# A change to a kernel

A Trainium2 kernel in raw Bass. Each change is traced through the code before it is run; then its result is given, and at the end why.

## The inputs

From the reference program:

~~~python
D_MODEL = 2048
BATCH = 1
SEQ = 512
DEPTH = 1
GRID_W = 64
CTX_LEN = 256
HEAD_DIM = 128
A_Q_HEADS = 6
A_KV_HEADS = 2
B_Q_HEADS = 6
B_KV_HEADS = 2
CONV_CH = D_MODEL - (A_Q_HEADS + B_Q_HEADS) * HEAD_DIM
CONV_WIDTH = 3
WINDOW = 128
Q_BLOCK = 128
ROPE_BASE = 10000.0
ROPE_PAIRS = HEAD_DIM // 4
NORM_EPS = 1e-6
NEG_INF = -1e30
ATTN_SCALE = HEAD_DIM ** -0.5
FFN_HIDDEN = ((8 * D_MODEL + 3 * 256 - 1) // (3 * 256)) * 256
KV_W_A = A_KV_HEADS * HEAD_DIM
KV_W_B = B_KV_HEADS * HEAD_DIM
OFF_AK = 0
OFF_AV = OFF_AK + KV_W_A
OFF_BK = OFF_AV + KV_W_A
OFF_BV = OFF_BK + KV_W_B
KV_COLS = OFF_BV + KV_W_B
OFF_AQ = KV_COLS
OFF_BQ = OFF_AQ + A_Q_HEADS * HEAD_DIM
OFF_CONV = OFF_BQ + B_Q_HEADS * HEAD_DIM
IN_COLS = OFF_CONV + 3 * CONV_CH
N_MOD = 6
kernel_name = "hybrid_parallel_groups_dit_block"
_drawn_inputs = setup_inputs
def setup_inputs(seed: int = 0) -> dict:
    key = jax.random.key(seed)
    ks = jax.random.split(key, 20)
    f32 = jnp.float32
    D, F, L = D_MODEL, FFN_HIDDEN, DEPTH
    def nrm(k, shape, scale):
        return jax.random.normal(k, shape, f32) * scale
    return {
        "x": nrm(ks[0], (BATCH, SEQ, D), 1.0),
        "c": nrm(ks[1], (BATCH, D), 1.0),
        "ctx": nrm(ks[2], (BATCH, CTX_LEN, D), 1.0),
        "c_ctx": nrm(ks[3], (D,), 1.0),
        "w_ada": nrm(ks[4], (L, D, N_MOD * D), D ** -0.5),
        "b_ada": nrm(ks[5], (L, N_MOD * D), 0.01),
        "g_mix_pre": 1.0 + nrm(ks[6], (L, D), 0.02),
        "g_mix_post": 1.0 + nrm(ks[7], (L, D), 0.02),
        "g_ffn_pre": 1.0 + nrm(ks[8], (L, D), 0.02),
        "g_ffn_post": 1.0 + nrm(ks[9], (L, D), 0.02),
        "w_in": nrm(ks[10], (L, D, IN_COLS), D ** -0.5),
        "q_norm": 1.0 + nrm(ks[11], (L, HEAD_DIM), 0.02),
        "k_norm": 1.0 + nrm(ks[12], (L, HEAD_DIM), 0.02),
        "sink": nrm(ks[13], (L, B_Q_HEADS), 1.0),
        "conv_w": nrm(ks[14], (L, CONV_WIDTH, CONV_CH), CONV_WIDTH ** -0.5),
        "w_out": nrm(ks[15], (L, D, D), D ** -0.5),
        "w_gate": nrm(ks[16], (L, D, F), D ** -0.5),
        "w_up": nrm(ks[17], (L, D, F), D ** -0.5),
        "w_down": nrm(ks[18], (L, F, D), F ** -0.5),
    }
def setup_inputs(seed=0):
    import zlib
    import numpy as np
    out = dict(_drawn_inputs(seed))
    spreads = {}
    factors = {'b_ada': 3.278,
     'g_mix_pre': 3.392,
     'g_mix_post': 4.75,
     'g_ffn_pre': 4.723,
     'g_ffn_post': 58.927,
     'q_norm': 35.022,
     'k_norm': 102.883,
     'sink': 8.0}
    for name, (base, spread) in spreads.items():
        noise = np.random.default_rng([zlib.crc32(name.encode()), seed]).standard_normal(out[name].shape)
        drawn = base * np.exp(spread * noise) if base else spread * noise
        out[name] = __import__('jax').numpy.asarray(drawn.astype(out[name].dtype))
    for name, factor in factors.items():
        out[name] = (out[name] * factor).astype(out[name].dtype)
    return out
~~~

## The kernel

This version passes the check below. Parts that the changes do not touch are left out, as marked.

~~~python
from contextlib import ExitStack
import concourse.bass as bass
from concourse import mybir
ALU = mybir.AluOpType
ACT = mybir.ActivationFunctionType
AX = mybir.AxisListType
F32 = mybir.dt.float32
F32R = mybir.dt.float32r
P = 128
D = 2048
KC = D // P
SEQ = 512
CTX = 256
TOK = SEQ + CTX
NQB = SEQ // P
HEADS = 12
A_HEADS = 6
GROUP = 3
# ... lines 19 to 21 left out
SCALE = float(P) ** -0.5
UCOLS = 256
UCH = 4
UNIT = UCH * UCOLS
RING = 4
# ... lines 27 to 30 left out
IN_JOBS = KV_JOBS + CONV_JOBS + Q_JOBS
# ... lines 32 to 34 left out
U_IN = ADA0_UNITS
U_OUT = U_IN + 4 * IN_JOBS
# ... lines 37 to 41 left out
ADA_ITEM = 4
LAG = 2
OUT_ORDER = (0, 3, 1, 2)
BASE = 16512
R_H = BASE
R_C = R_H + 65536
R_QKV = R_C + 32768
# ... lines 49 to 53 left out
def slot_in(u):
    v = u - U_IN
    return v % 2, ADA0_UNITS // 4 + v // 2 + 1
# ... lines 57 to 66 left out
def key_window(i):
    h, n = divmod(i, NQB)
    if h < A_HEADS:
        return 0, SEQ
    lo, hi = max(n - 1, 0), min(n + 2, NQB)
    return P * lo, P * (hi - lo)
def hybrid_block(nc, a, out):
# ... lines 74 to 76 left out
    def sem(name):
        return ctx.enter_context(nc.semaphore(name))
    with ctx:
        PS = ctx.enter_context(nc.psum_tensor("PS", [P, 8, 512], F32))
        psf = PS[:, :, :].rearrange("p b n -> p (b n)")
# ... lines 82 to 84 left out
        hhi = sb("hhi", [P, KC, SEQ], R_H, F32R)
# ... lines 86 to 91 left out
        qraw = sb("qraw", [P, 2, SEQ], R_C)
        qsq = sb("qsq", [P, 2, SEQ], R_C + 4096)
        qsw = sb("qsw", [P, 2, SEQ], R_C + 8192)
        gpre = sb("gpre", [P, 4, SEQ], R_C + 12288)
        gpost = sb("gpost", [P, 4, SEQ], R_C)
        zpad = sb("zpad", [P, 4, SEQ + 2], R_C + 20480)
        pt = sb("pt", [P, 2, 6, SEQ], R_C)
        prob = [sb(f"prob{n}", [P, TOK], R_C + 24576 + 3072 * n) for n in range(2)]
        ytok = sb("ytok", [P, NQB, D], R_C)
        xT = sb("xT", [P, KC, TOK], R_QKV)
        qT = sb("qT", [P, HEADS, SEQ], R_QKV)
        kT = sb("kT", [P, 4, TOK], R_QKV + 24576)
        vv = sb("vv", [P, 6, 512], R_QKV + 36864)
        ktmp = sb("ktmp", [P, 8, TOK], R_QKV)
        xtok2 = sb("xtok2", [P, NQB, D], R_QKV)
        grow = sb("grow", [P, D], R_QKV + 32768)
        h2t = sb("h2t", [P, 3, SEQ], R_QKV + 32768)
        diag = sb("diag", [P, KC, P], R_QKV + 40960)
        facc = sb("facc", [P, KC, SEQ], R_QKV)
# ... lines 111 to 119 left out
        def small(name, shape, dt=F32):
            n = 4
            for s in shape[1:]:
                n *= s
            t = sb(name, shape, at[0], dt)
            at[0] += (n + 31) // 32 * 32
            return t
        ident = small("ident", [P, P])
        ones = small("ones", [P, P])
        prob.append(sb("prob2", [P, TOK], at[0]))
        cosT = small("cosT", [P, SEQ])
        sinT = small("sinT", [P, SEQ])
        maskl = small("maskl", [P, P])
        maskr = small("maskr", [P, P])
        colA = small("colA", [P, 128])
        colB = small("colB", [P, 80])
        sil = small("sil", [P, 32])
# ... lines 137 to 142 stand in the diff
        qss = small("qss", [P, 4, 24])
        yss = small("yss", [P, NQB, OUT_JOBS])
        tss = small("tss", [P, 3, 4, NQB])
        ysq = small("ysq", [P, UCOLS])
        sinkc = small("sinkc", [P, A_HEADS])
        mx = small("mx", [P, 48])
        nb = small("nb", [P, 48])
        rsum = small("rsum", [P, 48])
        rinv = small("rinv", [P, 48])
        esink = small("esink", [P, 48])
# ... lines 153 to 181 left out
        unit_used = sem("unit_used")
# ... lines 183 to 185 left out
        x_turned = sem("x_turned")
        x_kept = sem("x_kept")
        row_kept = sem("row_kept")
        row_turned = sem("row_turned")
        mods = sem("mods")
        h_t = sem("h_t")
        h_hi = sem("h_hi")
# ... lines 193 to 198 stand in the diff
        ksq = sem("ksq")
        kstat = sem("kstat")
        kswap = sem("kswap")
        kdone = sem("kdone")
        qswap = sem("qswap")
        qsq_made = sem("qsq_made")
        qsum = sem("qsum")
        qdone = sem("qdone")
        zdone = sem("zdone")
        conv_y = sem("conv_y")
        dchain = sem("dchain")
        s_done = sem("s_done")
        nb_done = sem("nb_done")
        p_done = sem("p_done")
# ... lines 213 to 220 stand in the diff
        g_diag = sem("g_diag")
        g_row = sem("g_row")
        g_kept = sem("g_kept")
        y_sq = sem("y_sq")
        y_gated = sem("y_gated")
        x1_done = sem("x1_done")
        x1_sq = sem("x1_sq")
# ... lines 228 to 250 left out
        def _(sp):
            def w_load(slot, src):
                sp.dma_start(stage[:, slot, :].rearrange("p (k n) -> p k n", k=UCH), src).then_inc(stage_in[slot], 16)
            for b in range(4):
                for k in range(KC):
# ... lines 256 to 272 left out
            with sp.Fori(0, OUT_JOBS) as j:
                for q in range(4):
                    k = UCH * OUT_ORDER[q]
                    src = v_out[:, k:k + UCH, bass.ds(j * UCOLS, UCOLS)]
                    sp.wait_ge(lo_ready, U_OUT - 1 + q + 4 * j)
# ... lines 278 to 297 left out
            sp.wait_ge(stored, 16 * NQB)
        @block.gpsimd
        def _(pool):
# ... lines 301 to 312 left out
            pool.wait_ge(x1_done, NQB)
            nc.gpsimd.memset(facc[:, :, :].rearrange("p c n -> p (c n)"), 0.0).then_inc(facc_zero, 1)
        @block.scalar
        def _(act):
            def copy_(dst, src):
                return nc.scalar.activation(dst, src, ACT.Copy)
            def split_hi(u, slot, count):
                act.wait_ge(stage_in[slot], 16 * count)
                act.wait_ge(unit_used, u - RING + 1)
                copy_(whi[:, u % RING, :], stage[:, slot, :]).then_inc(hi_ready, 1)
            def sqrt_(use, dst, src):
                act.wait_ge(rms, RSQRT_STEPS * use + 1)
                nc.scalar.activation(dst, src, ACT.Sqrt).then_inc(rms, 1)
            ld = lambda dst, src: act.dma_start(dst, src).then_inc(const_in, 16)
# ... lines 327 to 343 left out
            for t in range(6):
                src = a["x"][P * t:P * t + P, :] if t < 4 else a["ctx"][P * (t - 4):P * (t - 4) + P, :]
                act.dma_start(xtok[:, t, :], src).then_inc(x_in[t], 16)
            act.dma_start(maskl[:], a["mask_left"]).then_inc(mask_in, 16)
            act.dma_start(maskr[:], a["mask_right"]).then_inc(mask_in, 16)
            act.wait_ge(cols_ready, 1)
            nc.scalar.activation(sil[:], cA, ACT.Silu).then_inc(silu_ready, 1)
            def keep_row(b):
                act.wait_ge(unit_used, 16 * b + 16)
                if b:
                    act.wait_ge(row_turned, b)
                copy_(row4[:, :], psf[0:4, 1024 * (b % 2):1024 * (b % 2) + 1024]).then_inc(row_kept, 1)
            def keep_x(g):
                t, c = g // 4, g % 4
                act.wait_ge(x_turned, g + 1)
                copy_(xT[:, 4 * c:4 * c + 4, P * t:P * t + P],
                      PS[:, 4 + g % 2, :].rearrange("p (c n) -> p c n", c=4)).then_inc(x_kept, 1)
            for u in range(ADA0_UNITS):
                act.wait_ge(stage_in[u % RING], 16 * (u // RING + 1))
                if u >= RING:
                    act.wait_ge(unit_used, u - RING + 1)
                copy_(whi[:, u % RING, :], stage[:, u % RING, :]).then_inc(hi_ready, 1)
# ... lines 366 to 379 left out
            for u in range(U_IN, U_IN + 4):
                split_hi(u, *slot_in(u))
            act.wait_ge(x_turned, 24)
            for j in range(KC):
                act.wait_ge(h_t, 2 * j + 1)
                copy_(hhi[:, j, :], xT[:, j, 0:SEQ]).then_inc(h_hi, 1)
                act.wait_ge(h_t, 2 * j + 2)
# ... lines 387 to 394 stand in the diff
                    act.wait_ge(kdone, 2)
                else:
                    act.wait_ge(h_lo, 2 * KC)
                copy_(ktmp[:, 0, 0:SEQ], PS[:, 0, :]).then_inc(bank_act, 1)
                copy_(ktmp[:, 0:2, SEQ:TOK], PS[:, 2, :].rearrange("p (s n) -> p s n", s=2)).then_inc(bank_act, 1)
                act.wait_ge(bank_act, 4 * b + 2)
                swap(ktmp[:, 7, 0:SEQ], ktmp[:, 0, 0:SEQ], kswap)
# ... lines 402 to 405 left out
            def k_swap_second(b):
                act.wait_ge(bank_dve, 2 * b + 1)
                act.wait_ge(kdone, 2 * b + 1)
                swap(ktmp[:, 7, 0:SEQ], ktmp[:, 1, 0:SEQ], kswap)
            def v_job(b):
                act.wait_ge(unit_used, U_IN + 8 * b + 8)
                for t in (0, 4):
                    copy_(vv[:, t:t + 2, UCOLS * b:UCOLS * b + UCOLS],
                          PS[:, 3 + t // 2, :].rearrange("p (t n) -> p t n", t=2)).then_inc(bank_act, 1)
            def conv_job(j):
                act.wait_ge(unit_used, U_C + 4 * j + 4)
                if j == 4:
                    act.wait_ge(zdone, 2)
                for s in range(2):
                    c = 2 * (j % 2) + s
                    dst = (gpre[:, c, :], gpost[:, c, :], zpad[:, c, 1:SEQ + 1])[j // 2]
                    copy_(dst, PS[:, 2 * (j % 3) + s, :]).then_inc(bank_act, 1)
            def q_job(j):
                act.wait_ge(unit_used, U_Q + 4 * j + 4)
                if j == 0:
                    act.wait_ge(kdone, 4)
                    act.wait_ge(conv_y, 4)
                else:
                    act.wait_ge(qdone, 2 * j)
# ... lines 430 to 437 stand in the diff
                    for s in range(2):
                        nc.scalar.activation(qsq[:, s, :], qraw[:, s, :], ACT.Square).then_inc(qsq_made, 1)
            for u in range(U_IN + 4, U_OUT + 4):
                e = u - 3
                if e == U_IN + 4:
                    k_job(0)
                if e == U_IN + 6:
# ... lines 445 to 455 left out
                    v_job(1)
                if e > U_C and (e - U_C) % 4 == 0:
                    j = (e - U_C) // 4 - 1
                    if j < CONV_JOBS:
                        conv_job(j)
                    else:
# ... lines 462 to 472 stand in the diff
                lo, w = key_window(i)
                act.wait_ge(nb_done, i + 1)
                if i == 2:
                    act.wait_ge(qdone, HEADS)
                if i >= 3:
                    act.wait_ge(pt_turned, i - 2)
                sc = qss[:, 3, i:i + 1] if h < A_HEADS else SCALE
                nc.scalar.activation(prob[i % 3][:, 512 - w:TOK], psf[:, s0 + 512 - w:s0 + TOK], ACT.Exp,
                                     bias=nb[:, i:i + 1], scale=sc, accum_out=rsum[:, i:i + 1]).then_inc(p_done, 1)
                if h >= A_HEADS:
                    nc.scalar.activation(esink[:, i:i + 1], sinkc[:, h - A_HEADS:h - A_HEADS + 1], ACT.Exp,
                                         bias=nb[:, i:i + 1]).then_inc(es_done, 1)
            def keep_pt(i):
                h, n = divmod(i, NQB)
                lo, w = key_window(i)
                act.wait_ge(pt_turned, i + 1)
                if i == NQB:
# ... lines 490 to 497 stand in the diff
            for i in range(4 * HEADS + LAG):
                if i < 4 * HEADS:
# ... lines 500 to 507 stand in the diff
            def y_squares(j):
                for t in range(NQB):
                    act.wait_ge(bank_dve, 4 + 2 * j + t // 2 + 1)
                    if j or t:
                        act.wait_ge(y_sq, NQB * j + t)
                    nc.scalar.activation(ysq[:], ytok[:, t, UCOLS * j:UCOLS * j + UCOLS], ACT.Square,
                                         accum_out=yss[:, t, j:j + 1]).then_inc(y_sq, 1)
            def keep_gate_row(c):
                act.wait_ge(g_row, c + 1)
                copy_(grow[:, 512 * c:512 * c + 512], PS[:, 6 + c % 2, :]).then_inc(g_kept, 1)
            for u in range(U_OUT + 4, U_FFN + 4):
                e = u - 3
                if u < U_FFN:
                    split_hi(u, *slot_in(u))
                else:
                    act.wait_ge(stage_in[u - U_FFN], 16 * (ffn_fills(u - U_FFN) + 1))
                    act.wait_ge(unit_used, e)
                    copy_(whi[:, u % RING, :], stage[:, u - U_FFN, :]).then_inc(hi_ready, 1)
                if e in (U_OUT + 3, U_OUT + 4):
                    keep_gate_row(2 * (e - U_OUT - 3))
                    keep_gate_row(2 * (e - U_OUT - 3) + 1)
                if (e - U_OUT) % 4 == 0:
                    y_squares((e - U_OUT) // 4 - 1)
            sqrt_(4, tss[:, 0, 2, :], tss[:, 0, 1, :])
            for t in range(NQB):
# ... lines 533 to 538 left out
            for j in range(KC):
# ... lines 540 to 545 left out
                copy_(hhi[:, j, :], h2t[:, j % 3, :]).then_inc(h2_hi, 1)
            def squares(d):
                act.wait_ge(unit_used, U_END - 8)
# ... lines 549 to 556 left out
            def keep_f(c):
                act.wait_ge(f_turned, c + 1)
                for t in range(2):
                    copy_(facc_tok[:, c, t, :], PS[:, 4 + t, :]).then_inc(f_kept_act, 1)
            def ffn(g, last):
                for r in range(GROUP_UNITS):
                    def silu(half):
                        act.wait_ge(unit_used, U_FFN + 1 + r + GROUP_UNITS * g)
# ... lines 565 to 567 left out
                    def upper(half):
                        for s in range(2):
                            act.wait_ge(hid_done, 4 * g + 2 * half + s + 1)
                            copy_(hidhi[:, 2 * half + s, :], sg[:, s, :]).then_inc(hid_hi, 1)
# ... lines 572 to 575 left out
                    if last and r >= 16:
# ... lines 577 to 579 left out
                    if not (last and r >= GROUP_UNITS - RING):
                        act.wait_ge(stage_in[r % RING], 16 * (ffn_fills(r % RING) + r // RING + 2) + 96 * g)
                        act.wait_ge(unit_used, U_FFN + 1 + r + GROUP_UNITS * g)
                        copy_(whi[:, r % RING, :], stage[:, r % RING, :]).then_inc(hi_ready, 1)
            with act.Fori(0, GROUPS - 1) as g:
                ffn(g, False)
            ffn(GROUPS - 1, True)
            sqrt_(6, tss[:, 2, 2, :], tss[:, 2, 1, :])
# ... lines 588 to 597 stand in the diff
                                        ALU.subtract).then_inc(lo_ready, 1)
            def rsqrt_head(use, dst, sums, n):
                nc.vector.tensor_scalar(dst, sums, 1.0 / n, EPS, ALU.mult, ALU.add).then_inc(rms, 1)
            def rsqrt_tail(use, mean, root, tmp):
                n = RSQRT_STEPS * use + 2
                steps = (
                    lambda: nc.vector.reciprocal(root, root),
                    lambda: nc.vector.tensor_tensor(tmp, root, root, ALU.mult),
                    lambda: nc.vector.tensor_tensor(tmp, tmp, mean, ALU.mult),
                    lambda: nc.vector.tensor_scalar(tmp, tmp, -0.5, 1.5, ALU.mult, ALU.add),
# ... lines 608 to 626 left out
            for u in range(ADA0_UNITS):
                split_lo(u, u % RING)
# ... lines 629 to 642 left out
            nc.vector.tensor_tensor(modc[:, 0:32], msum[:, :, 0], bA[:, 0:32], ALU.add).then_inc(mods, 1)
            nc.vector.tensor_tensor(modx[:, :], msum[:, :, 1], bA[:, 0:32], ALU.add).then_inc(mods, 1)
# ... lines 645 to 651 left out
            def h_full(j):
                nc.vector.tensor_scalar(xT[:, j, 0:SEQ], xT[:, j, 0:SEQ], gain[:, 0, j:j + 1], modc[:, j:j + 1],
                                        ALU.mult, ALU.add).then_inc(h_t, 1)
                nc.vector.tensor_scalar(xT[:, j, SEQ:TOK], xT[:, j, SEQ:TOK], gain[:, 1, j:j + 1],
                                        modx[:, j:j + 1], ALU.mult, ALU.add).then_inc(h_t, 1)
# ... lines 657 to 670 left out
            def ada_step():
# ... lines 672 to 682 left out
                else:
                    nc.vector.scalar_tensor_tensor(acc[:], w, sil[:, k:k + 1], acc[:], ALU.mult, ALU.add)\
                        .then_inc(ada_used, 1)
            def mod_block(b, sums=PS[:, 6, 0:8]):
                dve.wait_ge(ada_sum, b + 1)
                nc.vector.tensor_tensor(modc[:, 32 + 8 * b:40 + 8 * b], sums,
                                        bA[:, 32 + 8 * b:40 + 8 * b], ALU.add).then_inc(mod_add, 1)
            def k_job(b):
                dve.wait_ge(unit_used, U_IN + 8 * b + 4)
                nc.vector.tensor_copy(ktmp[:, 1, 0:SEQ], PS[:, 1, :]).then_inc(bank_dve, 1)
            def k_mean(s):
                dve.wait_ge(kstat, s + 1)
                rsqrt_head(1 + s, ktmp[:, 4, :], psf[:, 3072:3072 + TOK], P)
            def k_finish(b, s):
                raw, part, res = ktmp[:, s, :], ktmp[:, 7, 0:SEQ], kT[:, 2 * b + s, :]
                dve.wait_ge(bank_dve, 2 * b + 1)
                dve.wait_ge(bank_act, 4 * b + 2)
                if b == 0:
# ... lines 701 to 703 left out
                    link(nc.vector.scalar_tensor_tensor(part, part, kgs, sinT[:], ALU.mult, ALU.mult))
                    link(nc.vector.scalar_tensor_tensor(t[:, 0:SEQ], raw[:, 0:SEQ], kg, cosT[:], ALU.mult, ALU.mult))
                    link(nc.vector.tensor_scalar(t[:, SEQ:TOK], raw[:, SEQ:TOK], kg, None, ALU.mult))
                    link(nc.vector.tensor_tensor(t[:, 0:SEQ], t[:, 0:SEQ], part, ALU.add))
                    nc.vector.tensor_tensor(res, t, ktmp[:, 5, :], ALU.mult).then_inc(kdone, 1)
                else:
                    dve.wait_ge(kswap, 64 * (s + 3))
                    link(nc.vector.tensor_tensor(part, part, sinT[:], ALU.mult))
                    link(nc.vector.tensor_tensor(res[:, 0:SEQ], raw[:, 0:SEQ], cosT[:], ALU.mult))
                    link(nc.vector.tensor_copy(res[:, SEQ:TOK], raw[:, SEQ:TOK]))
                    nc.vector.tensor_tensor(res[:, 0:SEQ], res[:, 0:SEQ], part, ALU.add).then_inc(kdone, 1)
            def v_job(b):
                dve.wait_ge(unit_used, U_IN + 8 * b + 8)
                nc.vector.tensor_copy(vv[:, 2:4, UCOLS * b:UCOLS * b + UCOLS],
                                      PS[:, 4, :].rearrange("p (t n) -> p t n", t=2)).then_inc(bank_dve, 1)
            def q_finish(j, heads=(0, 1)):
# ... lines 720 to 726 stand in the diff
                        link(nc.vector.scalar_tensor_tensor(res, raw, qg, cosT[:], ALU.mult, ALU.mult))
                    else:
                        link(nc.vector.tensor_tensor(part, part, sinT[:], ALU.mult))
                        link(nc.vector.tensor_tensor(res, raw, cosT[:], ALU.mult))
                    nc.vector.tensor_tensor(res, res, part, ALU.add).then_inc(qdone, 1)
            def z_job(j):
                for s in range(2):
# ... lines 734 to 736 left out
                    nc.vector.tensor_tensor(z, z, gpre[:, c, :], ALU.mult).then_inc(zdone, 1)
            def conv(c):
                dve.wait_ge(zdone, 3 + c)
                y = gpre[:, c, :]
                link(nc.vector.tensor_scalar(y, zpad[:, c, 0:SEQ], tap(0, c), None, ALU.mult))
                link(nc.vector.scalar_tensor_tensor(y, zpad[:, c, 1:SEQ + 1], tap(1, c), y, ALU.mult, ALU.add))
                link(nc.vector.scalar_tensor_tensor(y, zpad[:, c, 2:SEQ + 2], tap(2, c), y, ALU.mult, ALU.add))
                nc.vector.tensor_tensor(y, y, gpost[:, c, :], ALU.mult).then_inc(conv_y, 1)
            for u in range(U_IN + 4, U_OUT + 4):
# ... lines 746 to 765 left out
                if e == U_C:
                    dve.wait_ge(unit_used, U_C)
# ... lines 768 to 771 left out
                if e == U_Q + 15:
                    dve.wait_ge(qsum, 3)
                    rsqrt_head(3, qss[:, 0, :], PS[:, 7, 0:24], P)
                if e == U_Q + 18:
                    rsqrt_tail(3, qss[:, 0, :], qss[:, 1, :], qss[:, 2, :])
                    link(nc.vector.tensor_scalar(qss[:, 3, :], qss[:, 1, :], SCALE, None, ALU.mult))
# ... lines 778 to 783 left out
                if e == U_C + 24:
                    z_job(5)
                if e == U_C + 25:
                    conv(2)
                if e == U_C + 26:
                    conv(3)
                for _ in range(ada_steps(u)):
# ... lines 791 to 836 stand in the diff
                    .then_inc(o_lo, 1)
            def keep_conv_lo(c):
                dve.wait_ge(o_hi, c + 1)
# ... lines 840 to 864 stand in the diff
                nc.vector.tensor_tensor(gain[:, 2, :], modc[:, 32:48], g_mix_post, ALU.mult).then_inc(mods, 1)
                dve.wait_ge(mods, 5)
                for k in range(KC):
                    ins = nc.vector.tensor_scalar(diag[:, k, :], ident[:], gain[:, 2, k:k + 1], None, ALU.mult)
                    if k % 4 == 3:
                        ins.then_inc(g_diag, 1)
            def y_job(j):
                dve.wait_ge(unit_used, U_OUT + 4 * j + 4)
# ... lines 873 to 876 left out
            def y_gate(j):
                dve.wait_ge(y_sq, NQB * j + NQB)
                dve.wait_ge(g_kept, j // 2 + 1)
                y = ytok[:, :, UCOLS * j:UCOLS * j + UCOLS]
                g = grow[:, UCOLS * j:UCOLS * j + UCOLS].unsqueeze(1).broadcast_to([P, NQB, UCOLS])
                nc.vector.tensor_tensor(y, y, g, ALU.mult).then_inc(y_gated, 1)
            gate_diag()
            for u in range(U_OUT + 4, U_FFN + 4):
                e = u - 3
                if (e - U_OUT) % 4 == 0:
                    y_job((e - U_OUT) // 4 - 1)
                if (e - U_OUT) % 4 == 2 and e > U_OUT + 4:
                    y_gate((e - U_OUT) // 4 - 1)
                for _ in range(ada_steps(u)):
                    ada_step()
                if u == U_OUT + 29:
                    mod_block(7)
                split_lo(u, slot_in(u)[0] if u < U_FFN else u - U_FFN)
            dve.wait_ge(mod_add, 8)
            nc.vector.scalar_tensor_tensor(gain[:, 3, :], modc[:, 64:80], 1.0, g_ffn_pre, ALU.add, ALU.mult)\
# ... lines 897 to 903 left out
            dve.wait_ge(x2_in, 16 * NQB)
            for t in range(NQB):
                nc.vector.scalar_tensor_tensor(ytok[:, t, :], ytok[:, t, :], tss[:, 0, 2, t:t + 1], xtok2[:, t, :],
                                               ALU.mult, ALU.add).then_inc(x1_done, 1)
            dve.wait_ge(x1_sq, NQB)
# ... lines 909 to 932 left out
            def ffn(g, last):
                for r in range(GROUP_UNITS):
                    if r in (7, 15):
                        half = r // 8
                        dve.wait_ge(unit_used, U_FFN + 1 + r + GROUP_UNITS * g)
# ... lines 938 to 946 left out
                    if r >= 16:
                        d = r - 16
                        dve.wait_ge(unit_used, U_FFN + 1 + r + GROUP_UNITS * g)
# ... lines 950 to 971 left out
            for t in range(NQB):
                r1 = tss[:, 2, 2, t:t + 1]
                x1 = ytok[:, t, :]
                nc.vector.scalar_tensor_tensor(otok[:, t, 0:1536].rearrange("p (c n) -> p c n", c=3),
                                               facc_tok[:, 0:3, t, :], r1,
                                               x1[:, 0:1536].rearrange("p (c n) -> p c n", c=3),
                                               ALU.mult, ALU.add).then_inc(o_made, 1)
                nc.vector.scalar_tensor_tensor(otok[:, t, 1536:D], PS[:, 4 + t, :], r1, x1[:, 1536:D],
                                               ALU.mult, ALU.add).then_inc(o_made, 1)
        @block.tensor
        def _(pe):
            mm = nc.tensor.matmul
# ... lines 984 to 995 left out
            def turn_rows(b):
                pe.wait_ge(row_kept, b + 1)
                for q in range(8):
                    n = 4 * (8 * b + q)
                    last = nc.tensor.transpose(PS[:, 6, n:n + 4], row4[:, P * q:P * q + P], ident[0:4, 0:4])
                last.then_inc(row_turned, 1)
            pe.wait_ge(silp_ready, 2)
            for u in range(ADA0_UNITS):
# ... lines 1004 to 1008 left out
                for s in range(2):
                    mm(PS[:, 2 * (b % 2) + s, :], c4, whi[:, u % RING, 512 * s:512 * s + 512],
                       start=(k == 0), stop=False)
                    last = mm(PS[:, 2 * (b % 2) + s, :], c4, wlo[:, u % RING, 512 * s:512 * s + 512],
                              start=False, stop=(k == KC - 1))
                last.then_inc(unit_used, 1)
                if 24 <= u < 48:
# ... lines 1016 to 1020 left out
                    for i in range(4):
                        n = P * (4 * c + i)
                        last = nc.tensor.transpose(PS[:, 4 + g % 2, P * i:P * i + P], xtok[:, t, n:n + P], ident[:])
                    last.then_inc(x_turned, 1)
# ... lines 1025 to 1027 left out
            def ada_reduce(b, bank=6, col=0):
                pe.wait_ge(ada_used, 16 * b + 16)
                pe.wait_ge(mod_add, b)
                for q in range(8):
                    last = mm(PS[:, bank, col + q:col + q + 1], acc[:, P * q:P * q + P], ones[:, 0:1], start=True, stop=True)
                last.then_inc(ada_sum, 1)
            def k_units(b, first):
                for q in range(4):
                    u = U_IN + 8 * b + q
                    pe.wait_ge(lo_ready, u + 1)
                    for i in range(UCH):
# ... lines 1039 to 1041 left out
                        for s in range(2):
                            w = wt(u % RING, i, s)
                            three(PS[:, s, :], w, (hhi[:, k, :], hlo[:, k, :]), k == 0, k == KC - 1)
                            last = three(PS[:, 2, CTX * s:CTX * s + CTX], w, (chi[:, k, :], clo[:, k, :]),
                                         (k, s) == (0, 0), (k, s) == (KC - 1, 1))
                    last.then_inc(unit_used, 1)
            def k_sum(s):
# ... lines 1049 to 1052 left out
                mm(PS[:, 7, 0:CTX], ones[:], ktmp[:, 2 + s, SEQ:TOK], start=True, stop=True).then_inc(kstat, 1)
            def v_units(b):
                for q in range(4):
                    u = U_IN + 8 * b + 4 + q
                    pe.wait_ge(lo_ready, u + 1)
                    for i in range(UCH):
# ... lines 1059 to 1061 left out
                        for t in range(6):
# ... lines 1063 to 1066 left out
                            last = three(PS[:, 3 + t // 2, UCOLS * (t % 2):UCOLS * (t % 2) + UCOLS], x, w,
                                         k == 0 and t % 2 == 0, k == KC - 1 and t % 2 == 1)
                    last.then_inc(unit_used, 1)
# ... lines 1070 to 1084 left out
            def product(banks, slot, q, first, last_, x=(hhi, hlo), chunk_ready=None):
                for i in range(UCH):
# ... lines 1087 to 1089 left out
                    for s in range(2):
                        last = three(PS[:, banks + s, :], wt(slot, i, s), (x[0][:, k, :], x[1][:, k, :]),
                                     first and i == 0, last_ and i == UCH - 1)
                return last
            def q_sum(j):
                pe.wait_ge(qsq_made, 2 * j + 2)
                for s in range(2):
                    for n in range(NQB):
                        c = NQB * (2 * j + s) + n
                        last = mm(PS[:, 7, c:c + 1], qsq[:, s, P * n:P * n + P], ones[:, 0:1], start=True, stop=True)
                last.then_inc(qsum, 1)
            def q_units(i3, sums):
                for r in range(3):
                    pe.wait_ge(bank_act, 4 + 2 * r + 6 * i3)
                    for q in range(4):
                        n = 4 * r + q
                        pe.wait_ge(lo_ready, U_C + 1 + n + 12 * i3)
                        product(2 * r, n % RING, q, q == 0, q == 3).then_inc(unit_used, 1)
# ... lines 1108 to 1117 left out
            def scores(i):
                h, n = divmod(i, NQB)
                kv = h // GROUP
                lo, w = key_window(i)
                if n == 0:
                    pe.wait_ge(qdone, h + 1)
                if i >= 2:
                    pe.wait_ge(p_done, i - 1)
                s0 = 1024 * (i % 2)
                qb = qT[:, h, P * n:P * n + P]
                mm(psf[:, s0 + 512 - w:s0 + 512], qb, kT[:, kv, lo:lo + w], start=True, stop=True)
                mm(psf[:, s0 + 512:s0 + TOK], qb, kT[:, kv, SEQ:TOK], start=True, stop=True).then_inc(s_done, 1)
            def turn(i):
# ... lines 1131 to 1166 stand in the diff
                    k = k0 + i
                    w = (whi[:, q, UCOLS * i:UCOLS * i + UCOLS], wlo[:, q, UCOLS * i:UCOLS * i + UCOLS])
                    for t in range(NQB):
                        o = (hhi[:, k, P * t:P * t + P], hlo[:, k, P * t:P * t + P])
                        last = three(PS[:, banks + t // 2, UCOLS * (t % 2):UCOLS * (t % 2) + UCOLS], o, w,
                                     (q, i, t % 2) == (0, 0, 0), (q, i, t % 2) == (3, UCH - 1, 1))
                last.then_inc(unit_used, 1)
            def first_out_unit(q, chunks):
                pe.wait_ge(lo_ready, U_OUT + 1 + q)
                pe.wait_ge(o_lo, chunks)
                out_unit(0, q)
            def gate_row(c):
                pe.wait_ge(g_diag, c + 1)
                if c >= 2:
                    pe.wait_ge(g_kept, c - 1)
                for i in range(4):
                    last = mm(PS[:, 6 + c % 2, P * i:P * i + P], ones[:], diag[:, 4 * c + i, :], start=True, stop=True)
                last.then_inc(g_row, 1)
# ... lines 1185 to 1199 stand in the diff
            first_out_unit(3, 4 + HEADS)
# ... lines 1201 to 1208 stand in the diff
                        pe.wait_ge(bank_dve, 4 + 2 + 6 * i3)
                    for q in range(4):
                        pe.wait_ge(lo_ready, U_OUT + 5 + 4 * r + q + 12 * i3)
                        out_unit(2 * ((r + 1) % 3), q)
                    if r == 2:
                        ada_reduce(6 + i3)
            for q in range(4):
                pe.wait_ge(lo_ready, U_FFN - 3 + q)
                out_unit(2, q)
            def turn_x1(j):
                if j >= 2:
                    pe.wait_ge(h2_t, j - 1)
                for t in range(NQB):
                    last = mm(PS[:, 4 + j % 2, P * t:P * t + P], ytok[:, t, P * j:P * j + P], diag[:, t, :],
                              start=True, stop=True)
                last.then_inc(h2_turned, 1)
            def h2_chunk(j):
                if j + 2 < KC:
                    turn_x1(j + 2)
                pe.wait_ge(h2_lo, j + 1)
            pe.wait_ge(x1_diag, NQB)
            turn_x1(0)
            turn_x1(1)
            def turn_f(c):
# ... lines 1233 to 1236 left out
                for t in range(NQB):
                    for i in range(4):
                        last = nc.tensor.transpose(PS[:, 4 + t, P * i:P * i + P],
                                                   facc[:, 4 * c + i, P * t:P * t + P], ident[:])
                last.then_inc(f_turned, 1)
            def ffn(g, first=False, last=False):
                r = 0
                for job in range(4):
# ... lines 1245 to 1251 left out
                    for q in range(4):
                        pe.wait_ge(lo_ready, U_FFN + 1 + r + GROUP_UNITS * g)
                        product(2 * (job % 2), r % RING, q, q == 0, q == 3, (hhi, hlo),
                                h2_chunk if first and job == 0 else None).then_inc(unit_used, 1)
                        r += 1
                for d in range(8):
# ... lines 1258 to 1262 left out
                    product(2 * (d % 2), r % RING, 0, True, True, (hidhi, hidlo),
                            (lambda i: pe.wait_ge(hid_lo, 1 + i + 4 * g)) if d == 0 else None).then_inc(unit_used, 1)
# ... lines 1265 to 1273 left out
            pe.wait_ge(f_sqsum, KC)
            for t in range(NQB):
                last = mm(PS[:, 0, t:t + 1], fsum[:, P * t:P * t + P], ones[:, 0:1], start=True, stop=True)
            last.then_inc(f_stat, 1)
# ... lines 1278 to 1315 left out
~~~

## The check

Each version is built for the chip and then run in the instruction-level simulator with its race detector on. The run must end, and the outputs must be finite and agree with the reference within bounds. A version can fail by a data race, a semaphore race, a deadlock, NaN or inf, wrong values, a read of memory that it has not written, or a refusal by the build. The simulator fills memory that was never written with NaN and refuses most reads of bytes that still belong to an earlier tile.

## Change 1, to the kernel above

~~~diff
--- before.py
+++ after.py
@@ -137,6 +137,7 @@
         silp = small("silp", [P, 64 + 124], F32R)
         msum = small("msum", [P, 32, 4])
         modc = small("modc", [P, 96])
+        adac = small("adac", [P, 8])
         modx = small("modx", [P, 32])
         gain = small("gain", [P, 5, KC])
         xss = small("xss", [P, 4, 6])
@@ -193,6 +194,7 @@
         h_lo = sem("h_lo")
         ada_used = sem("ada_used")
         ada_sum = sem("ada_sum")
+        ada_kept = sem("ada_kept")
         mod_add = sem("mod_add")
         bank_act = sem("bank_act")
         bank_dve = sem("bank_dve")
@@ -213,8 +215,7 @@
         es_done = sem("es_done")
         pn_done = sem("pn_done")
         pt_turned = sem("pt_turned")
-        pt_lat = sem("pt_lat")
-        pt_ctx = sem("pt_ctx")
+        pt_kept = sem("pt_kept")
         o_done = sem("o_done")
         o_hi = sem("o_hi")
         o_lo = sem("o_lo")
@@ -387,8 +388,7 @@
                 copy_(chi[:, j, :], xT[:, j, SEQ:TOK]).then_inc(h_hi, 1)
             def swap(dst, src, done):
                 for s in range(4):
-                    act.dma_start(dst[32 * (s ^ 1):32 * (s ^ 1) + 32, :], src[32 * s:32 * s + 32, :])\
-                        .then_inc(done, 16)
+                    act.dma_start(dst[32 * (s ^ 1):32 * (s ^ 1) + 32], src[32 * s:32 * s + 32]).then_inc(done, 16)
             def k_job(b):
                 act.wait_ge(unit_used, U_IN + 8 * b + 4)
                 if b:
@@ -430,8 +430,7 @@
                 for s in range(2):
                     copy_(qraw[:, s, :], PS[:, 2 * (j % 3) + s, :]).then_inc(bank_act, 1)
                 act.wait_ge(bank_act, 20 + 2 * j + 2)
-                for s in range(2):
-                    swap(qsw[:, s, :], qraw[:, s, :], qswap)
+                swap(qsw[:, :, :], qraw[:, :, :], qswap)
                 if j < 3:
                     if j:
                         act.wait_ge(qsum, j)
@@ -462,11 +461,8 @@
                         q_job(j - CONV_JOBS)
                 if e == U_Q + 16:
                     sqrt_(3, qss[:, 1, :], qss[:, 0, :])
-                split_hi(u, *slot_in(u))
-            act.wait_ge(unit_used, U_OUT)
-            for c in range(4):
-                act.wait_ge(conv_y, c + 1)
-                copy_(hhi[:, 12 + c, :], gpre[:, c, :]).then_inc(o_hi, 1)
+                if u < U_OUT + 3:
+                    split_hi(u, *slot_in(u))
             def exp_item(i):
                 h = i // NQB
                 s0 = 1024 * (i % 2)
@@ -490,8 +486,18 @@
                     act.wait_ge(o_lo, 4)
                 if h >= 2:
                     act.wait_ge(o_done, h - 1)
-                copy_(pt[:, h % 2, lo // P:(lo + w) // P, P * n:P * n + P],
-                      psf[:, 2048 + lo:2048 + lo + w].rearrange("p (k n) -> p k n", n=P)).then_inc(pt_lat, 1)
+                if i == ADA_ITEM + KC - LAG:
+                    copy_(adac[:], PS[:, 5, CTX:CTX + 8]).then_inc(ada_kept, 1)
+                kept = pt[:, h % 2, :, P * n:P * n + P]
+                turned = psf[:, 2048:2048 + TOK].rearrange("p (k n) -> p k n", n=P)
+                if w == SEQ:
+                    copy_(kept, turned).then_inc(pt_kept, 1)
+                else:
+                    copy_(kept[:, lo // P:(lo + w) // P], turned[:, lo // P:(lo + w) // P])
+                    copy_(kept[:, 4:6], turned[:, 4:6]).then_inc(pt_kept, 1)
+            def keep_conv_hi(c):
+                act.wait_ge(conv_y, c + 1)
+                copy_(hhi[:, 12 + c, :], gpre[:, c, :]).then_inc(o_hi, 1)
             def keep_o_hi(h):
                 act.wait_ge(o_done, h + 1)
                 copy_(hhi[:, h, :], PS[:, 6 + h % 2, :]).then_inc(o_hi, 1)
@@ -500,8 +506,12 @@
                     exp_item(i)
                 if i >= LAG:
                     keep_pt(i - LAG)
-                if i % 4 == 3 and i > 4:
-                    keep_o_hi(i // 4 - 1)
+                if i == 0:
+                    split_hi(U_OUT + 3, *slot_in(U_OUT + 3))
+                if 1 <= i < 5:
+                    keep_conv_hi(i - 1)
+                if i % 4 == 1 and i > 8:
+                    keep_o_hi(i // 4 - 2)
             keep_o_hi(HEADS - 1)
             for t in range(NQB):
                 act.dma_start(xtok2[:, t, :], a["x"][P * t:P * t + P, :]).then_inc(x2_in, 16)
@@ -588,10 +598,12 @@
         @block.vector
         def _(dve):
             own = [0]
-            def link(ins):
+            def mark(ins):
                 own[0] += 1
                 ins.then_inc(dchain, 1)
-                dve.wait_ge(dchain, own[0])
+                return own[0]
+            def link(ins):
+                dve.wait_ge(dchain, mark(ins))
             def split_lo(u, slot):
                 dve.wait_ge(hi_ready, u + 1)
                 nc.vector.tensor_tensor(wlo[:, u % RING, :], stage[:, slot, :], whi[:, u % RING, :].bitcast(F32),
@@ -720,7 +732,7 @@
                 for s in heads:
                     h = 2 * j + s
                     dve.wait_ge(bank_act, 20 + 2 * j + 2)
-                    dve.wait_ge(qswap, 128 * j + 128)
+                    dve.wait_ge(qswap, 64 * j + 64)
                     part, res, raw = qsw[:, s, :], qT[:, h, :], qraw[:, s, :]
                     if h < A_HEADS:
                         link(nc.vector.scalar_tensor_tensor(part, part, qgs, sinT[:], ALU.mult, ALU.mult))
@@ -791,46 +803,52 @@
                     ada_step()
                 if u == U_OUT + 2:
                     mod_block(4)
-                split_lo(u, slot_in(u)[0])
+                if u < U_OUT + 3:
+                    split_lo(u, slot_in(u)[0])
             dve.wait_ge(mask_in, 32)
-            def row_max(i):
+            def item(i):
                 h, n = divmod(i, NQB)
                 s0 = 1024 * (i % 2)
-                lo, w = key_window(i)
-                dve.wait_ge(s_done, i + 1)
-                if h >= A_HEADS:
-                    if n > 0:
-                        left = psf[:, s0 + 512 - w:s0 + 512 - w + P]
-                        link(nc.vector.tensor_tensor(left, left, maskl[:], ALU.add))
-                    if n < NQB - 1:
-                        right = psf[:, s0 + 512 - P:s0 + 512]
-                        link(nc.vector.tensor_tensor(right, right, maskr[:], ALU.add))
-                link(nc.vector.tensor_reduce(mx[:, i:i + 1], psf[:, s0 + 512 - w:s0 + TOK], AX.X, ALU.max))
-                if h < A_HEADS:
-                    nc.vector.tensor_scalar(nb[:, i:i + 1], mx[:, i:i + 1], qss[:, 3, i:i + 1], -1.0,
-                                            ALU.mult, ALU.mult).then_inc(nb_done, 1)
-                else:
-                    link(nc.vector.tensor_scalar(mx[:, i:i + 1], mx[:, i:i + 1], SCALE,
-                                                 sinkc[:, h - A_HEADS:h - A_HEADS + 1], ALU.mult, ALU.max))
-                    nc.vector.tensor_scalar(nb[:, i:i + 1], mx[:, i:i + 1], -1.0, None, ALU.mult)\
-                        .then_inc(nb_done, 1)
-            def normalise(i):
-                h = i // NQB
-                lo, w = key_window(i)
-                dve.wait_ge(p_done, i + 1)
-                if h >= A_HEADS:
-                    dve.wait_ge(es_done, i - NQB * A_HEADS + 1)
-                    link(nc.vector.tensor_tensor(rsum[:, i:i + 1], rsum[:, i:i + 1], esink[:, i:i + 1], ALU.add))
-                link(nc.vector.reciprocal(rinv[:, i:i + 1], rsum[:, i:i + 1]))
-                p = prob[i % 3][:, 512 - w:TOK]
-                nc.vector.tensor_scalar(p, p, rinv[:, i:i + 1], None, ALU.mult).then_inc(pn_done, 1)
-            def keep_pt(i):
-                h, n = divmod(i, NQB)
-                dve.wait_ge(pt_turned, i + 1)
-                if h >= 2:
-                    dve.wait_ge(o_done, h - 1)
-                nc.vector.tensor_copy(pt[:, h % 2, 4:6, P * n:P * n + P],
-                                      PS[:, 5, 0:CTX].rearrange("p (k n) -> p k n", n=P)).then_inc(pt_ctx, 1)
+                w = key_window(i)[1]
+                new, old = i < 4 * HEADS, i >= 1
+                o = slice(i - 1, i)
+                if new:
+                    dve.wait_ge(s_done, i + 1)
+                masked = False
+                if new and h >= A_HEADS and n > 0:
+                    left = psf[:, s0 + 512 - w:s0 + 512 - w + P]
+                    masked = mark(nc.vector.tensor_tensor(left, left, maskl[:], ALU.add))
+                summed = False
+                if old:
+                    dve.wait_ge(p_done, i)
+                if old and i - 1 >= NQB * A_HEADS:
+                    dve.wait_ge(es_done, i - NQB * A_HEADS)
+                    summed = mark(nc.vector.tensor_tensor(rsum[:, o], rsum[:, o], esink[:, o], ALU.add))
+                if new and h >= A_HEADS and n < NQB - 1:
+                    if masked:
+                        dve.wait_ge(dchain, masked)
+                    right = psf[:, s0 + 512 - P:s0 + 512]
+                    masked = mark(nc.vector.tensor_tensor(right, right, maskr[:], ALU.add))
+                if old:
+                    if summed:
+                        dve.wait_ge(dchain, summed)
+                    turned = mark(nc.vector.reciprocal(rinv[:, o], rsum[:, o]))
+                if new:
+                    if masked:
+                        dve.wait_ge(dchain, masked)
+                    link(nc.vector.tensor_reduce(mx[:, i:i + 1], psf[:, s0 + 512 - w:s0 + TOK], AX.X, ALU.max))
+                    if h < A_HEADS:
+                        nc.vector.tensor_scalar(nb[:, i:i + 1], mx[:, i:i + 1], qss[:, 3, i:i + 1], -1.0,
+                                                ALU.mult, ALU.mult).then_inc(nb_done, 1)
+                    else:
+                        link(nc.vector.tensor_scalar(mx[:, i:i + 1], mx[:, i:i + 1], SCALE,
+                                                     sinkc[:, h - A_HEADS:h - A_HEADS + 1], ALU.mult, ALU.max))
+                        nc.vector.tensor_scalar(nb[:, i:i + 1], mx[:, i:i + 1], -1.0, None, ALU.mult)\
+                            .then_inc(nb_done, 1)
+                if old:
+                    dve.wait_ge(dchain, turned)
+                    p = prob[(i - 1) % 3][:, 512 - key_window(i - 1)[1]:TOK]
+                    nc.vector.tensor_scalar(p, p, rinv[:, o], None, ALU.mult).then_inc(pn_done, 1)
             def keep_o_lo(h):
                 dve.wait_ge(o_hi, 4 + h + 1)
                 nc.vector.tensor_tensor(hlo[:, h, :], PS[:, 6 + h % 2, :], hhi[:, h, :].bitcast(F32), ALU.subtract)\
@@ -840,25 +858,22 @@
                 dve.wait_ge(conv_y, c + 1)
                 nc.vector.tensor_tensor(hlo[:, 12 + c, :], gpre[:, c, :], hhi[:, 12 + c, :].bitcast(F32),
                                         ALU.subtract).then_inc(o_lo, 1)
-            for i in range(4 * HEADS + LAG):
-                if i < 4 * HEADS:
-                    row_max(i)
-                if 1 <= i <= 4 * HEADS:
-                    normalise(i - 1)
+            for i in range(4 * HEADS + 1):
+                item(i)
                 if i < 2:
                     q_finish(Q_JOBS - 1, (i,))
-                if i == 2:
-                    dve.wait_ge(qdone, HEADS)
-                if i >= LAG:
-                    keep_pt(i - LAG)
+                if i == 1:
+                    split_lo(U_OUT + 3, slot_in(U_OUT + 3)[0])
                 if 2 <= i < 6:
                     keep_conv_lo(i - 2)
                 if ADA_ITEM <= i < ADA_ITEM + KC:
                     ada_step()
-                if i == ADA_ITEM + KC:
-                    mod_block(5, PS[:, 5, CTX:CTX + 8])
-                if i % 4 == 0 and i > 4:
+                if i == ADA_ITEM + KC + 1:
+                    dve.wait_ge(ada_kept, 1)
+                    mod_block(5, adac[:])
+                if i % 4 == 2 and i > 8:
                     keep_o_lo(i // 4 - 2)
+            keep_o_lo(HEADS - 2)
             keep_o_lo(HEADS - 1)
             def gate_diag():
                 dve.wait_ge(mod_add, 2)
@@ -1131,36 +1146,33 @@
                 lo, w = key_window(i)
                 pe.wait_ge(pn_done, i + 1)
                 if i:
-                    pe.wait_ge(pt_lat, i)
-                    pe.wait_ge(pt_ctx, i)
+                    pe.wait_ge(pt_kept, i)
                 else:
                     pe.wait_ge(bank_act, 8 + 2 * (CONV_JOBS + Q_JOBS))
                 if i == ADA_ITEM + KC - LAG:
                     ada_reduce(5, 5, CTX)
-                if i == ADA_ITEM + KC - LAG + 1:
-                    pe.wait_ge(mod_add, 6)
                 for k in range(w // P):
                     s = 512 - w + P * k
                     nc.tensor.transpose(psf[:, 2048 + lo + P * k:2048 + lo + P * k + P], prob[i % 3][:, s:s + P], ident[:])
                 for k in range(2):
                     last = nc.tensor.transpose(PS[:, 5, P * k:P * k + P], prob[i % 3][:, 512 + P * k:640 + P * k], ident[:])
                 last.then_inc(pt_turned, 1)
-            def values(h):
+            def values(h, keys):
                 kv = h // GROUP
-                pe.wait_ge(pt_lat, 4 * h + 4)
-                pe.wait_ge(pt_ctx, 4 * h + 4)
-                if h == 0:
-                    pe.wait_ge(mod_add, 5)
-                if h >= 2:
-                    pe.wait_ge(o_lo, 4 + h - 1)
+                if 4 in keys:
+                    pe.wait_ge(pt_kept, 4 * h + 4)
+                    if h == 0:
+                        pe.wait_ge(mod_add, 5)
+                    if h >= 2:
+                        pe.wait_ge(o_lo, 4 + h - 1)
                 o = PS[:, 6 + h % 2, :]
-                mm(o, vv[:, 4, P * kv:P * kv + P], pt[:, h % 2, 4, :], start=True, stop=False)
-                mm(o, vv[:, 5, P * kv:P * kv + P], pt[:, h % 2, 5, :], start=False, stop=False)
-                for k in range(4):
-                    q0, q1 = (0, SEQ) if h < A_HEADS else (P * max(k - 1, 0), P * min(k + 2, NQB))
-                    last = mm(o[:, q0:q1], vv[:, k, P * kv:P * kv + P], pt[:, h % 2, k, q0:q1], start=False,
+                for k in keys:
+                    every = h < A_HEADS or k >= 4
+                    q0, q1 = (0, SEQ) if every else (P * max(k - 1, 0), P * min(k + 2, NQB))
+                    last = mm(o[:, q0:q1], vv[:, k, P * kv:P * kv + P], pt[:, h % 2, k, q0:q1], start=(k == 4),
                               stop=(k == 3))
-                last.then_inc(o_done, 1)
+                if 3 in keys:
+                    last.then_inc(o_done, 1)
             def out_unit(banks, q):
                 k0 = UCH * OUT_ORDER[q]
                 for i in range(UCH):
@@ -1185,15 +1197,16 @@
             for i in range(4 * HEADS + LAG):
                 if i < 4 * HEADS:
                     scores(i)
-                if i % 4 == 2 and i > 4:
-                    values(i // 4 - 1)
+                if i >= 6 and i % 4 != 1:
+                    h, part = divmod(i - 6, 4)
+                    values(h, ((4, 5), (0, 1), (2, 3))[part])
                 if i == 4 * HEADS + 1:
                     pe.wait_ge(p_done, 4 * HEADS)
                     first_out_unit(0, 4 + 4)
                 if i >= LAG:
                     turn(i - LAG)
             first_out_unit(1, 4 + 4)
-            values(HEADS - 1)
+            values(HEADS - 1, (4, 5, 0, 1, 2, 3))
             first_out_unit(2, 4 + 8)
             gate_row(0)
             gate_row(1)
@@ -1201,8 +1214,7 @@
             gate_row(2)
             gate_row(3)
             pe.wait_ge(g_kept, 4)
-            pe.wait_ge(pt_lat, 4 * HEADS)
-            pe.wait_ge(pt_ctx, 4 * HEADS)
+            pe.wait_ge(pt_kept, 4 * HEADS)
             with pe.Fori(0, 2) as i3:
                 for r in range(3):
                     if r == 2:
~~~

### Trace

1. Hunks in order.
- `adac` [P, 8] and semaphore `ada_kept` are added; `pt_lat` and `pt_ctx` give way to `pt_kept`.
- `swap` drops the trailing index; `q_job` swaps both heads at once, and `q_finish` waits `64 * j + 64`.
- The last split (unit U_OUT+3) leaves the unit loop on scalar and vector for the attention loop. The block `act.wait_ge(unit_used, U_OUT)` plus conv copies becomes `keep_conv_hi`.
- Scalar `keep_pt` copies all six key blocks and `adac`; `keep_o_hi` moves to i%4==1.
- Vector: `mark`/`link`; `item(i)` merges `row_max(i)` and `normalise(i-1)`; `keep_pt` and its `qdone` wait go; `mod_block(5)` moves to i=21; `keep_o_lo` moves to i%4==2.
- Tensor: `turn` waits `pt_kept`; `values` is split into three parts over banks 6/7.

2. Space and names. `adac` adds 32 bytes and the full total is in left-out lines, so no sum is formed. Two semaphores go and two come. `adac` has one writer, the copy at item 18, and one reader, `mod_block(5, adac[:])`.

3. Swap. `qsw[:, :, :][32*s:32*s+32]` is [32, 2, 512] on both sides, with partitions in dim 0 only. Four DMAs of 16 make 64 per job, so job 5 is complete at 384 = 64*5+64. Could job j+1's increments fill job j's count? `act.wait_ge(qdone, 2 * j)` precedes the next job's swap, and `qdone` follows the full wait. Closed. The k swaps are still four DMAs each, so 64*(s+3) holds.

4. Last split. U_OUT+3 is issued on scalar at i=0 after `exp_item(0)`. It needs `unit_used` ≥ U_OUT, the last q unit, already issued by the tensor engine before `scores(0)`. The load waits `lo_ready` ≥ U_OUT-1+3 = U_OUT+2, and vector's loop now ends with unit U_OUT+2, giving U_OUT+3. Vector does `split_lo` at i=1 in the same unit order. `first_out_unit(3)` needs U_OUT+4, reached there. No cycle.

5. The removed scalar waits. `unit_used >= U_OUT` protected `hhi[:, 12+c]` from the q matmuls. `keep_conv_hi(0)` runs at i=1, after `split_hi(U_OUT+3)` at i=0 waited for exactly U_OUT. The `conv_y` waits stood before `exp_item(0)`, whose `prob[0]` at R_C+24576..27648 overlaps `zpad` (R_C+20480..28704). Is that write now free to meet a conv read? `q_job(0)` already has `act.wait_ge(conv_y, 4)`, and each conv links its taps before that increment. Ordered.

6. Overlays of `pt`. Head 0 takes R_C+0..12288 (`qraw`, `qsq`, `qsw`). Its first write is `keep_pt(0)` at i=2, after `exp_item(2)` waited `qdone` 12; that also covers `prob[2]` over `cosT`/`sinT`. Head 1 takes R_C+12288..24576, over `gpre`. `if i == NQB: act.wait_ge(o_lo, 4)` holds for the whole copy, and the vector ctx writer that needed its own `qdone` wait is gone.

7. `item` by hand. i=0: no old part, reduce then `nb`. i=1: waits `s_done` 2, `p_done` 1, marks the reciprocal, links the reduce, writes `nb[1]`, scales `prob[0]`. i=25 (h=6, n=1): left add marked, `es_done` 25-24=1, rsum add marked, wait on left, right add marked, wait on sum, reciprocal, wait on right, reduce linked. The Trainium skill says a same-engine read after write on VectorE needs a wait; every such pair here has one: mask to reduce, sum to reciprocal, reciprocal to scale (`dve.wait_ge(dchain, turned)`), mx to nb. `dchain` is raised only by this in-order queue, so a lower threshold is met by its own increment. i=48: h=12, yet every use of it is under `new`, which is False; `key_window(47)` gives the scale range.

8. Pipeline progress. PE iteration i: `scores(i)` wants `p_done` i-1 and `turn(i-2)` wants `pn_done` i-1 and `pt_kept` i-2. `pn_done` i-1 comes from item(i-1); `pt_kept` i-2 comes from scalar iteration i-1. item(i) wants exp(i-1), which wants `nb_done` i and `pt_turned` i-3; both come from earlier iterations. `exp_item(i)` reuses `prob[i % 3]` after `pt_turned` i-2, meaning turn(i-3). No loop of waits.

9. `values`. i=6,7,8 gives head 0 parts 0,1,2; i=9 is skipped; i=46,47,48 gives head 10; head 11 follows whole. Part 0 waits `pt_kept` 4h+4, scalar iteration 4h+5, before PE iteration 4h+6 depends on it. Does the interleaving break the open accumulation? Scores use banks 0-3, turns and `ada_reduce(5, 5, CTX)` banks 4-5, so no start flag touches bank 6+h%2. Key 4 starts, key 3 stops and increments `o_done`. B-head key ranges match the blocks copied.

10. Bank 6/7 reuse. `values(h)` waits `o_lo` 4+h-1, so `keep_o_lo(h-2)` is finished, itself after `keep_o_hi(h-2)`. `keep_o_hi` runs at i=9..49 for h=0..10, then 11; `keep_o_lo` at i=10..46 for 0..9, then 10 and 11. Counts reach 16. `values(2)` at PE 14 needs `o_lo` 5, from vector i=10. `gate_row(0)` on bank 6 waits `g_diag`, which vector raises after `keep_o_lo(11)`. `keep_pt` for head h waits `o_done` h-1, so the pt half is free.

11. `keep_pt` banks. For w=512 one copy reads 768 columns over banks 4-5, all six blocks written by `turn`. Otherwise two copies run and only the second increments. Could the first still be reading bank 4 when `turn(i+1)` writes? The Trainium skill calls ScalarE's queue strict FIFO, and the second copy starts behind the first on that datapath, so the increment covers both. This is the least explicit edge, but it leaves no visible overlap.

12. `adac`. Vector ada steps at i=4..19 give `ada_used` 96; PE iteration 20 does turn(18), waiting `pt_kept` 18 before writing bank 5 columns 256..263. Scalar copies after `pt_turned` 19; vector waits `ada_kept` at i=21. Turns touch only columns 0..255 of bank 5, so losing the `mod_add` 6 wait harms nothing; `ada_reduce(6)` still waits it.

13. Weighing: no fault was found. The riskiest new access is the two-copy `keep_pt` with one increment, closed by the in-order queue and `pe.wait_ge(pt_kept, i)`. Next is `exp_item(0)` over `zpad`, closed by `act.wait_ge(conv_y, 4)` in `q_job`. The forecast is a pass.

Verdict before the run: it passes the check (chance of passing: 88 in 100).

### Result

The version passed the check.

## Why change 1 passed

A near version failed with a data race:

~~~text
PsumBankConflict: PSUM bank conflict (core 0): DVE READ(PS) and the earlier PE WRITE(PS) both use PSUM bank 5, partitions 0-31, and nothing orders them: the earlier instruction is PE instruction #2754 and engine DVE is only synchronized with PE instructions through #2748.
Prior Instruction I-7421 :  PE Matmult out=[dt.float32@PS_set+2688:[[4096, 128], [1, 128]]] in=[dt.float32@ident_87_set:[[128, 128], [1, 128]], dt.float32@prob0_66_set+640:[[768, 128], [1, 128]]] start_tensor_calc=True stop_tensor_calc=True is_transpose=True tile_size=(128, 128) tile_position=(0, 0)  update:S[pt_turned]++1
[cut]
~~~

From that version to this one:

~~~diff
--- before.py
+++ after.py
@@ -138,4 +138,5 @@
         msum = small("msum", [P, 32, 4])
         modc = small("modc", [P, 96])
+        adac = small("adac", [P, 8])
         modx = small("modx", [P, 32])
         gain = small("gain", [P, 5, KC])
@@ -194,4 +195,5 @@
         ada_used = sem("ada_used")
         ada_sum = sem("ada_sum")
+        ada_kept = sem("ada_kept")
         mod_add = sem("mod_add")
         bank_act = sem("bank_act")
@@ -485,4 +487,6 @@
                 if h >= 2:
                     act.wait_ge(o_done, h - 1)
+                if i == ADA_ITEM + KC - LAG:
+                    copy_(adac[:], PS[:, 5, CTX:CTX + 8]).then_inc(ada_kept, 1)
                 kept = pt[:, h % 2, :, P * n:P * n + P]
                 turned = psf[:, 2048:2048 + TOK].rearrange("p (k n) -> p k n", n=P)
@@ -865,6 +869,7 @@
                 if ADA_ITEM <= i < ADA_ITEM + KC:
                     ada_step()
-                if i == ADA_ITEM + KC:
-                    mod_block(5, PS[:, 5, CTX:CTX + 8])
+                if i == ADA_ITEM + KC + 1:
+                    dve.wait_ge(ada_kept, 1)
+                    mod_block(5, adac[:])
                 if i % 4 == 2 and i > 8:
                     keep_o_lo(i // 4 - 2)
@@ -1147,6 +1152,4 @@
                 if i == ADA_ITEM + KC - LAG:
                     ada_reduce(5, 5, CTX)
-                if i == ADA_ITEM + KC - LAG + 1:
-                    pe.wait_ge(mod_add, 6)
                 for k in range(w // P):
                     s = 512 - w + P * k
~~~

The easiest place to break is the read of ada block 5's sums in PSUM bank 5. `turn(18)` runs `ada_reduce(5, 5, CTX)` and then transposes `prob[0]` into the same bank. `mod_block` waits only for `ada_sum`, which is raised before those transposes.

In the near version VectorE read the bank itself through `mod_block(5, PS[:, 5, CTX:CTX + 8])`. The message names a DVE read and PE instruction #2754, a transpose of `prob0` at offset 2688 (bank 5, column 128) that raises `pt_turned`. DVE was synchronized only through #2748. The `mod_add` 6 wait before `turn(19)` could not help against `turn(18)`'s own transposes.

In the kernel before the change, vector's `keep_pt(18)` waited for `pt_turned` 19 just before `mod_block(5, ...)`; the change removes that wait.

Here ScalarE copies the sums to `adac` after `act.wait_ge(pt_turned, i + 1)`, and VectorE waits for `ada_kept` and reads SBUF. `turn(19)` waits for `pt_kept` 19, raised by a copy queued behind the `adac` copy, so the `mod_add` 6 wait can go. The deciding rule, from the message and the Trainium skill's PSUM page, is that accesses by two engines conflict by bank and quadrant, whatever the columns. The run with the change passed; a chip was not run.

The trace in hindsight. The forecast was right. Step 12 decided it: the scalar copy follows `pt_turned` 19 and vector waits for `ada_kept`. Its reason for dropping the other wait is false: "Turns touch only columns 0..255 of bank 5, so losing the `mod_add` 6 wait harms nothing". Disjoint columns protect nothing, as the near run's column-128 write against a read at column 256 shows; `pt_kept` 19 before `turn(19)` does. Step 13 ranked the two-copy `keep_pt` riskiest and left the read of these sums out. The other counts hold on recounting. The pass supports step 11's single increment in the simulator only. Step 2 formed no space sum because lines are left out; the build accepted the layout.

To carry over. When a block that waited for a PSUM bank's last write is moved to another engine, check each remaining reader of that bank on the old engine for a wait covering every write to the bank that is not itself held behind the read, including writes to other columns issued after the value it wants.
